# A change to a kernel

A Trainium2 kernel in raw Bass. Each change is traced through the code before it is run; then its result is given, and at the end why.

## The inputs

From the reference program:

~~~python
D_MODEL = 1024
BATCH = 1
SEQ = 512
DEPTH = 2
HEAD_DIM = 64
N_HEADS_TOTAL = D_MODEL // HEAD_DIM
N_HEADS_A = N_HEADS_TOTAL // 4
N_HEADS_B = N_HEADS_TOTAL // 4
N_HEADS_C = N_HEADS_TOTAL // 2
N_KV_C = N_HEADS_C // 4
N_IDX_HEADS = 4
IDX_DIM = HEAD_DIM
TOPK_MAX = 256
WINDOW = 128
BLOCK = 128
ROPE_THETA = 10000.0
NORM_EPS = 1e-6
MIX_WIDTH = N_HEADS_TOTAL * HEAD_DIM
D_FF = -(-8 * D_MODEL // (3 * 256)) * 256
_COLS = (N_HEADS_A * HEAD_DIM, HEAD_DIM, HEAD_DIM,
         N_IDX_HEADS * IDX_DIM, IDX_DIM, N_IDX_HEADS,
         N_HEADS_B * HEAD_DIM, N_HEADS_B * HEAD_DIM, N_HEADS_B * HEAD_DIM,
         N_HEADS_C * HEAD_DIM, N_KV_C * HEAD_DIM, N_KV_C * HEAD_DIM)
IN_COLS = sum(_COLS)
CHUNK = 64
Q_BLOCK = 128
RMS_EPS = 1e-6
SUBLN_EPS = 1e-5
D_MIX = D_MODEL
D_FF_2 = 4 * D_MODEL
DA_WIDTH = D_MIX // 4
DA_V = 64
DA_HEADS = DA_WIDTH // DA_V
DA_QK = DA_V // 2
MLA_WIDTH = D_MIX // 4
MLA_V = 64
MLA_HEADS = MLA_WIDTH // MLA_V
MLA_NOPE = 64
def setup_inputs(seed=0):
    out = dict(first_inputs(seed))
    for name, value in second_inputs(seed + 1).items():
        if name != "x":
            out[name + "_2"] = value
    return out
def setup_inputs(seed=0):
    import zlib
    import numpy as np
    out = dict(_drawn_inputs(seed))
    spreads = {}
    factors = {'ln1': 3.907,
     'ln2': 6.288,
     'qn_a': 8.0,
     'kn_a': 8.0,
     'qn_c': 8.0,
     'kn_c': 8.0,
     'sinks': 22.199,
     'g_out': 5.52,
     'norm_g_2': 16.191,
     'diff_lambda_2': 8.0,
     'diff_subln_g_2': 200.0,
     'mla_q_norm_g_2': 64.0,
     'mla_kv_norm_g_2': 60.127,
     'conv_b_2': 60.176,
     'ssm_norm_g_2': 64.0,
     'b_ada_2': 3.57,
     'a_log_2': 2.69,
     'd_skip_2': 64.0}
    for name, (base, spread) in spreads.items():
        noise = np.random.default_rng([zlib.crc32(name.encode()), seed]).standard_normal(out[name].shape)
        drawn = base * np.exp(spread * noise) if base else spread * noise
        out[name] = jnp.asarray(drawn.astype(out[name].dtype))
    for name, factor in factors.items():
        out[name] = (out[name] * factor).astype(out[name].dtype)
    return out
~~~

## The kernel

This version passes the check below. Parts that the changes do not touch are left out, as marked.

~~~python
import math
from contextlib import ExitStack
import numpy as np
import concourse.bass as bass
from concourse import mybir
F32 = mybir.dt.float32
I32 = mybir.dt.int32
ALU = mybir.AluOpType
ACT = mybir.ActivationFunctionType
AX = mybir.AxisListType
P = 128
SEQ = 512
D = 1024
DEPTH = 2
KT = D // P
QT = SEQ // P
HD = 64
# ... lines 18 to 58 left out
def constants():
    c = np.zeros((P, C_N), np.float32)
    i = np.arange(P)
    c[:, C_IDENT:C_IDENT + P] = np.eye(P)
# ... lines 63 to 66 left out
    c[:, C_STRICTNEG:C_STRICTNEG + P] = np.where(i[:, None] < i[None, :], 0, NEG)
    c[:, C_CAUSALNEG:C_CAUSALNEG + P] = np.where(i[None, :] <= i[:, None], 0, NEG)
    c[:, C_BAND:C_BAND + P] = np.where(i[None, :] > i[:, None], 0, NEG)
    c[:, C_BAND + P:C_BAND + 2 * P] = np.where(i[None, :] <= i[:, None], 0, NEG)
# ... lines 71 to 73 left out
    c[:, C_DELTA:C_DELTA + P] = np.eye(P)
    c[:, C_CHUNK + SEQ - P:C_CHUNK + SEQ] = np.where(i[None, :] // 64 <= i[:, None] // 64, 0, NEG)
    inv = (1.0 / (np.float32(10000.0) ** (np.arange(0, HD, 2, dtype=np.float32) / np.float32(HD)))).astype(np.float32)
    ang = np.arange(SEQ, dtype=np.float32)[None, :] * inv[i % 64 // 2][:, None]
    c[:, C_COS:C_COS + SEQ] = np.cos(ang)
    c[:, C_SIN:C_SIN + SEQ] = np.where(i[:, None] % 2 == 0, -np.sin(ang), np.sin(ang))
# ... lines 80 to 83 left out
    m[:, 8:12] = (i[:, None] // 32) == np.arange(4)[None, :]
# ... lines 85 to 87 left out
    m[:, 12] = np.where(i < HD, 1.0 / 16, 1.0)
    for l in range(DEPTH):
        m[:, 2 + l] = 0.8 - 0.6 * np.exp(-0.3 * l)
    inv2 = (1.0 / (np.float32(10000.0) ** (np.arange(0, 32, 2, dtype=np.float32) / np.float32(32)))).astype(np.float32)
    m[64:96, 4] = inv2[np.arange(32) % 16]
# ... lines 93 to 101 left out
    def after(self, l, k):
        return self.sem, l * self.per + (self.base + k)
# ... lines 104 to 119 left out
        self.turn[group] = t + 1
        b = group[t % len(group)]
        self.where[job] = (b, self.uses[b])
        self.uses[b] += 1
    def bank(self, l, job):
        return self.where[(l,) + job][0]
    def has(self, l, job):
        return (l,) + job in self.where
    def before(self, l, job):
        b, n = self.where[(l,) + job]
        return self.free[b], n
    def ready(self, l, job):
        b, n = self.where[(l,) + job]
        return self.full[b], n + 1
    def taken(self, l, job):
        b, n = self.where[(l,) + job]
        return self.free[b], n + 1
MAIN = (0, 1, 2, 3)
# ... lines 138 to 149 stand in the diff
GROUPS1 = [("c", 4 * kv, 4, i) for kv in range(2) for i in range(QT)]
GROUPS1 += [("a", 0, 4, 0), ("a", 0, 4, 1), ("a", 0, 2, 2), ("a", 2, 2, 2), ("a", 0, 2, 3), ("a", 2, 2, 3)]
NC1 = 2 * QT
def keys_of(group):
    kind, h, nh, i = group
    return list(range(max(i - 1, 0), i + 1)) if kind == "c" else list(range(i + 1))
def chunks_of(group):
    n = group[2] * len(keys_of(group))
    return [(0, min(n, 4))] + ([(4, n)] if n > 4 else [])
def woven(*streams):
    out = []
    for start, end, chunks in streams:
        for n, chunk_ in enumerate(chunks):
            out.append((start + (end - start) * (n + 0.5) / len(chunks), chunk_))
    return [st for _, chunk_ in sorted(out, key=lambda x: x[0]) for st in chunk_]
def group_slots(groups):
    out = []
    for j in range(len(groups) + 3):
        early, late = [], []
        if 0 <= j - 3 < len(groups):
            early.append(("on", groups[j - 3]))
        if j < len(groups):
            early.append(("sc", groups[j]))
        if 0 <= j - 2 < len(groups):
            late.append(("pv", groups[j - 2]))
        if 0 <= j - 1 < len(groups):
            late.append(("tp", groups[j - 1]))
        if 0 <= j - 3 < len(groups):
            late.append(("ot", groups[j - 3]))
        out += [early, late]
    return out
def stick_slots():
    out = []
    for s in range(4 + 4):
        slot = []
        if 0 <= s - 3 < 4:
            slot.append(("bon", s - 3))
        if 0 <= s - 2 < 4:
            slot.append(("bpv", s - 2))
        if s < 4:
            slot += [("bz", s, 0), ("bz", s, 1), ("bl", s)]
        if 0 <= s - 1 < 4:
            slot += [("br", s - 1, 0), ("br", s - 1, 1), ("be", s - 1)]
        if s < 4:
            slot.append(("bs", s))
        if s - 3 in (1, 3):
            slot.append(("bot", (s - 3) // 2))
        out += [[st] for st in slot]
    return out
# ... lines 199 to 231 left out
def ffn_steps(units, wide, when, after):
    o, turn, at = [], 0, None
    for t, u in enumerate(units):
        if when and t == when[-1] + 2:
            o.append(("mb", at))
        o.append(("unit",) + u)
        turn += closes(u)
        if t + 2 < len(units):
            o.append(("S",) + units[t + 2])
        if t in when:
            p = when.index(t)
            o += [("ma", 2 * p), ("ma", 2 * p + 1), ("mt", p)]
        if when and t == when[-1] + 1:
            at = 4 * ((turn + 1) % 2)
            o.append(("mm", at))
        if u[0] == "gu" and u[2] == wide - 1:
            o.append(("turn", u[1]))
        o += after(t)
    return o
def order1(l):
    if l == 0:
        o = [("nq",), ("mg", 0), ("ns", 0)]
        for s in range(1, MOD_FIRST):
            o += [("mg", s), ("mp", s - 1)]
        o += [("mp", MOD_FIRST - 1), ("prep",), ("nh", 0)]
    else:
# ... lines 258 to 292 stand in the diff
    for n in range(KT):
        o += [("wo", 1, n, 1), ("xq", n, 1)] + ([("xa", n - 1, 1)] if n > 1 else [])
        if n == 0:
            o += [("xa", KT - 1, 0)]
        if n == 1:
            o += [("ns", 1, 0), ("nh", 1, 0)]
    o += [("xa", KT - 1, 1), ("early",), ("ns", 1, 1), ("nh", 1, 1), ("tn",)]
    def between(t):
        u = FFN1[t - 1] if t else FFN1[0]
        o = [("xs", 2 * u[2]), ("xs", 2 * u[2] + 1)] if u[0] == "dn" and u[1] == 1 and u[3] == 1 else []
        return o + ([("angles",)] if (l, t) == (DEPTH - 1, len(FFN1) - 3) else [])
    o += ffn_steps(FFN1, 2, PIECE_AT1, between)
    o += [("xs", KT - 2), ("xs", KT - 1)]
    return o
# ... lines 307 to 313 stand in the diff
LAST1[slab_of(1, FFN1[1])] = product(FFN1[1], 2)
LAST1.update({("mod", s): ("mg", s) for s in range(MOD_SLABS) if not MOD_EARLY <= s < MOD_FIRST})
def plan_banks(layers, jobs_of, full, free, base):
    b = Banks(full, free, base)
    for l, steps in enumerate(layers):
        for st in steps:
            for job, group in jobs_of(st):
                b.add((l,) + job, group)
    return b
def unit_jobs(sets, u):
    n = sets.index(u[:3])
    b = 4 * (n % 2)
    return [(product(u, j), (b + j,)) for j in (range(4) if n > 1 else (1, 2))] if opens(u) else []
def early_jobs(sets):
    return [(product(u, j), (4 * n + j,)) for n, u in enumerate(sets[:2]) for j in (0, 3)]
def jobs1(st):
    kind = st[0]
    if kind == "unit":
# ... lines 332 to 334 left out
    if kind == "pj":
        return [(("proj", st[1]), PROJ)] if st[2] == 0 else []
    if kind == "projv":
        return [(st, PROJ)]
    if kind == "wo":
# ... lines 340 to 346 left out
    if kind == "idx":
# ... lines 348 to 352 left out
    if kind == "tp":
        return [(st + (j,), TURN[j:j + 1]) for j in range(len(chunks_of(GROUPS1[st[1]])))]
    if kind == "pss":
        return [(st, OUT)]
    if kind in ("ot", "bot"):
        return [(st, SMALL)]
    if kind in ("mg", "mp"):
# ... lines 360 to 410 left out
def tile2(n):
    return [[("proj", 3)]] if n == 3 else [[("pj", n, 0)], [("pj", n, 1)], [("pj", n, 2)], [("proj", n)]]
def order2(l):
# ... lines 414 to 417 left out
    o += [("projv", 0), ("projv", 1), ("projv", 2), ("projv", 3)]
    o += [st for c in tile2(5) for st in c] + [("conv", 5), ("dt",), ("silu", 0)]
    dense = [c for n in range(4) for c in tile2(n)]
    dense[8] += [("cqss",)]
    dense += [[("kvss",), ("kr",)]]
    dense += [c for n in range(10, 14) for c in tile2(n)]
    dense += [[("silu", 1)]] + [[("mq", h)] for h in range(4)] + [[("mk", h)] for h in range(4)]
    dense += [[("mqr", h)] for h in range(4)] + [[("mv", i)] for i in range(QT)]
# ... lines 426 to 436 left out
    o += woven((0.03, 1.1, dense), (0.1, 0.93, scans))
    slots = group_slots2(range(len(GROUPS2)))
    keys = [c for n in range(14, 18) for c in tile2(n)]
    o += woven((0.01, 1, keys), (-0.15, 0.53, [[("sz",)], [("sn", 0)], [("sn", 1)]]),
               (0.1, 1, [c for slot in slots[:NM2] for c in slot]))
    o += woven((0.25, 1, [[("wo", 0, n)] for n in range(KT)]), (-0.15, 1.07, [c for slot in slots[NM2:] for c in slot]))
    for n in range(KT):
        o += [("wo", 1, n, 0)] + ([("ys", 0, n - 1, 0)] if n else [])
    o += [("wo", 1, 0, 1), ("ys", 0, KT - 1, 0), ("wo", 1, 1, 1), ("ys", 0, 0, 1), ("post", 0, 0)]
    todo = [[("xu", k, 0), ("xq", k, 0)] for k in range(KT)]
    for n in range(2, KT):
        m = KT * (n - 1) // (KT - 2)
        o += [("wo", 1, n, 1), ("ys", 0, n - 1, 1)] + [st for c in todo[KT * (n - 2) // (KT - 2):m] for st in c]
# ... lines 450 to 452 left out
    def sums(t):
        u = FFN2[t - 1] if t else FFN2[0]
        return [(s, 1, n) for s in ("ys", "yg") for n in (2 * u[2], 2 * u[2] + 1)] if u[0] == "dn" and u[1] == 1 and u[3] == 1 else []
    o += ffn_steps(FFN2, 1, PIECE_AT2 if l < DEPTH - 1 else (), sums)
# ... lines 457 to 459 left out
SLABS2 = ([("xbc", 0), ("bv", 0), ("cq", 0), ("z", 0), ("mix", 0), ("aqk", 0)]
          + [("wo", s) for s in range(2)] + ffn_slabs(2))
LAST2 = {("xbc", 0): ("proj", 9), ("bv", 0): ("projv", 3), ("cq", 0): ("proj", 2), ("z", 0): ("proj", 13),
         ("mix", 0): ("mv", 3), ("aqk", 0): ("proj", 17)}
LAST2.update({("wo", 0): ("wo", 0, KT - 1), ("wo", 1): ("wo", 1, KT - 1, 1)})
LAST2.update({slab_of(2, u): product(u, 3) for u in FFN2 if closes(u)})
LAST2[slab_of(2, FFN2[1])] = product(FFN2[1], 2)
WIDTHS = {(1, "mod"): SLAB, (1, "qi"): SLAB, (1, "v"): KT * V_N, (1, "kq"): SLAB, (1, "qa"): SLAB, (1, "qb"): SLAB // 2,
          (1, "wo"): SLAB, (1, "gu"): SLAB, (2, "cq"): SLAB, (2, "bv"): KT * (P + 296), (2, "mix"): 1280,
          (2, "xbc"): SLAB, (2, "z"): SLAB, (2, "aqk"): SLAB, (2, "wo"): SLAB, (2, "gu"): SLAB}
# ... lines 470 to 473 left out
def jobs2(st):
    kind = st[0]
# ... lines 476 to 479 left out
    if kind == "pj":
        return [(("proj", st[1]), PROJ)] if st[2] == 0 else []
    if st == ("proj", 3) or kind in ("projv", "mq", "mk", "mv", "wo"):
        return [(st, PROJ)]
    if kind in ("xd", "G"):
# ... lines 485 to 487 left out
    if kind in ("cqss", "kvss", "kr", "mqr", "dtt"):
        return [(st, OUT + SMALL)]
    if kind in ("sn", "ot"):
# ... lines 491 to 499 left out
    if kind in ("ns", "post"):
# ... lines 501 to 514 left out
for _l in range(DEPTH):
    for _key in ([("mod", s) for s in range(MOD_EARLY)] if _l == 0 else []) + SLABS1:
        ALL_SLABS.append((1, _l) + _key)
        if _l == 0 and _key == ("qb", 0):
# ... lines 519 to 522 left out
class Slabs:
    def __init__(self, block, landed):
        self.landed, self.block = landed, block
        self.at = {key: (n % RING, 16 * (n // RING + 1)) for n, key in enumerate(ALL_SLABS)}
    def slot(self, l, key):
        return self.at[(self.block, l) + key][0]
    def ready(self, l, key):
        slot, count = self.at[(self.block, l) + key]
        return self.landed[slot], count
def build(nc, A, out):
    ctx = ExitStack()
    with ctx:
# ... lines 535 to 545 left out
        SPT = sb("SPT", [P, 6, SEQ])
# ... lines 547 to 595 left out
        def weights(blk, l, u, n):
# ... lines 597 to 608 left out
            sums = [quarters(SPT[:, 3 * (n % 2) + j, 0:P * kp], kp) for j in range(3)]
            return w[:, lo, left], w[:, hi, left], w[:, lo, right], w[:, hi, right], sums
# ... lines 611 to 681 left out
        s1 = dict(
            mod=sig("mod_ready", 1),
            sq=sig("norm_squares", 2 * KT), ha=sig("half_squares_added", 2 * (KT - 1)), rstd=sig("norm_rstd", 3), xn=sig("norm_scaled", 3 * KT),
            h=sig("h_ready", 3 * KT), psq=sig("head_squares", len(NORMED)),
            prs=sig("head_rstd", len(NORMED)), pn=sig("head_normed", len(NORMED)),
            rope=sig("roped", len(ROPED)),
            pa=sig("head_correction", len(NORMED)), pc=sig("roped_cos", len(ROPED)),
# ... lines 689 to 692 left out
            sc=sig("scores_masked", len(GROUPS1)), ex=sig("exp_done", len(GROUPS1)),
            uq=sig("out_squares", len(GROUPS1)), uv=sig("out_mean", len(GROUPS1)), ur=sig("out_rstd", len(GROUPS1)),
            un=sig("out_normed", len(GROUPS1)),
# ... lines 696 to 703 left out
        taken = sem("mod_taken")
# ... lines 705 to 709 left out
        bk1 = plan_banks(STEPS1, jobs1, full, free, [1] * 8)
# ... lines 711 to 731 left out
        def head_turned(l, n):
            k = roped_at[n]
            return halves_turned[k % 2], 32 * (l * (len(ROPED) // 2) + k // 2 + 1)
        def x_ready(l, k):
            return s2["x"].after(l, k + 1)
        normed_at = {n: k for k, n in enumerate(NORMED)}
        roped_at = {n: k for k, n in enumerate(ROPED)}
        pos_in = sem("pos_in")
        @block.sync
        def _(sp):
# ... lines 742 to 751 left out
            for n, (blk, l, kind, s) in enumerate(ALL_SLABS):
                if n >= RING:
                    b0, l0, k0, s0 = ALL_SLABS[n - RING]
                    sp.wait_ge(*(bk1 if b0 == 1 else bk2).ready(l0, (LAST1 if b0 == 1 else LAST2)[(k0, s0)]))
                w = width(blk, kind, s)
                sp.dma_start(slots[:, n % RING, 0:w], A["slabs"][n, :, 0:w]).then_inc(landed[n % RING], 16)
                if n == RING - 1:
                    for j in range(len(EARLY_SLABS)):
                        sp.dma_start(early_slab(j), A["slabs"][len(ALL_SLABS) + j, :, 0:SLAB]).then_inc(early_in[j], 16)
                if n == MOD_EARLY:
                    sp.dma_start(cst[:, 2 * P:C_MISC], A["consts"][:, 2 * P:C_MISC]).then_inc(tables_in, 16)
                if blk == 1:
                    for t in TURNED_BEHIND.get((kind, s), ()):
                        k = roped_at[t]
                        if t in NORMED:
                            sp.wait_ge(*s1["pn"].after(l, normed_at[t] + 1))
                        else:
                            sp.wait_ge(*bk1.taken(l, ("proj", t)))
                        if k >= 2:
# ... lines 771 to 778 stand in the diff
                                             PT[HD - HD * e:P - HD * e, t, :]).then_inc(keys_shared[SHARED.index(t)], 16)
                    for p in BEHIND1.get((kind, s), ()):
                        if p == 0:
                            sp.wait_ge(*bk1.ready(l, ("wo", 1, 0, 0)))
                        if p >= 2:
                            sp.wait_ge(*ma1.after(l, p - 1))
                        piece(l, p)
                elif l < DEPTH - 1:
                    for p in BEHIND2.get((kind, s), ()):
                        if p == 0:
                            sp.wait_ge(*bk2.ready(l, ("wo", 1, 0, 0)))
                        if p >= 2:
                            sp.wait_ge(*ma2.after(l, p - 1))
                        piece(DEPTH + l, p)
            for half in range(2):
                sp.wait_ge(out_ready[half], QT)
                sp.dma_start(out[0].rearrange("(t p) (a n) -> p t a n", p=P, a=2)[:, :, half, :],
                             U[:, 0:8, :].rearrange("p (t a) n -> p t a n", a=2)[:, :, half, :]).then_inc(out_done, 16)
            sp.wait_ge(out_done, 32)
        @block.gpsimd
        def _(pool):
# ... lines 800 to 806 left out
            def slab_sums(blk, l, n):
# ... lines 808 to 813 left out
                elif blk == 1:
                    pool.wait_ge(*bk1.ready(l, ("wo", 1, 0, 0)))
                else:
                    pool.wait_ge(*bk2.ready(l, ("wo", 1, 0, 0)))
# ... lines 818 to 826 left out
            for l in range(DEPTH):
                for st in STEPS1[l]:
# ... lines 829 to 831 left out
                    elif kind == "pss":
# ... lines 833 to 838 left out
                    elif kind == "rope":
# ... lines 840 to 890 left out
        def _(pe):
# ... lines 892 to 990 left out
            for l in range(DEPTH):
                for st in STEPS1[l]:
# ... lines 993 to 1036 left out
                            c = SIDES[st[2]]
                            pe.wait_ge(*s1["ha"].after(l, (KT - 1) * (st[2] + 1)))
                            mm = pe.matmul(dst[:, c], ones, XQ[:, 0, c], start=True, stop=True)
                        elif l:
                            mm = closing_sums(l - 1, dst)
                        else:
                            for k in range(KT):
                                pe.wait_ge(*first1.after(l, k + 1))
                                mm = pe.matmul(dst[:, :], ones, hT[:, k, :], start=(k == 0), stop=(k == KT - 1))
                        mm.then_inc(*done)
                    elif kind == "tables":
                        pe.wait_ge(tables_in, 16)
                    elif kind in ("pj", "proj"):
                        n = st[1]
                        part = st[2] if kind == "pj" else 3
                        name, col = SLAB_OF_TILE[n]
                        key = (name, 0)
                        b = bk1.bank(l, ("proj", n))
# ... lines 1055 to 1061 stand in the diff
                        if part == 3:
                            mm.then_inc(full[b], 1)
                    elif kind == "projv":
                        i = st[1]
                        pe.wait_ge(*sl1.ready(l, ("v", 0)))
                        w8 = ring[:, sl1.slot(l, ("v", 0)), 0:KT * V_N].rearrange("p (k n) -> p k n", k=KT)
                        gemm(dst[:, 0:V_N], lambda k: hT[:, k, P * i:P * i + P], lambda k: w8[:, k, 0:V_N],
                             KT).then_inc(*done)
                    elif kind == "pss":
                        pe.wait_ge(*s1["psq"].after(l, normed_at[st[1]] + 1))
                        pe.matmul(dst[:, :], bd64, sqb[:, normed_at[st[1]] % 2, :], start=True,
# ... lines 1073 to 1079 stand in the diff
                            b = bk1.bank(l, st + (("even", "odd")[j],))
                            pe.matmul(bank[b][:, 0:P * (i + 1)], PT[p, QI + hp, P * i:P * i + P],
                                      PT[p, KI + j, 0:P * (i + 1)], start=True, stop=True).then_inc(full[b], 1)
                    elif kind == "bz":
                        _, h, s = st
                        pe.wait_ge(*bk1.taken(l, ("proj", KB + h // 2)))
                        p = slice(HD * (h % 2), HD * (h % 2) + HD)
                        for kt in (2 * s, 2 * s + 1):
                            b = bk1.bank(l, st + (kt % 2 if s == 0 else 0,))
                            c = 256 if kt == 3 else 0
                            mm = pe.matmul(bank[b][:, c:c + SEQ - P * kt], PT[p, KB + h // 2, P * kt:P * kt + P],
                                           PT[p, QB + h // 2, P * kt:SEQ], start=True, stop=True)
                            if kt != 2:
                                mm.then_inc(full[b], 1)
                    elif kind == "br":
                        _, h, s = st
                        pe.wait_ge(*s1["bsp"].after(l, h + 1))
                        for kt in (2 * s, 2 * s + 1):
                            b = bk1.bank(l, st + (kt % 2 if s == 0 else 0,))
                            c = 256 if kt == 3 else 0
                            for j in range(kt, QT):
                                w = cst[:, C_TRI:C_TRI + P] if j == kt else ones
                                mm = pe.matmul(bank[b][:, c + P * (j - kt):c + SEQ - P * kt], w,
                                               SP[h % 2][:, tri[j]:tri[j + 1]], start=(j == kt), stop=(j == QT - 1))
                            if kt != 2:
                                mm.then_inc(full[b], 1)
# ... lines 1106 to 1112 stand in the diff
                                mm = pe.matmul(dst[:, HD * j:HD * j + HD], Z[h % 2][:, c:c + P],
                                               VT[:, kt, V_B + HD * h:V_B + HD * h + HD], start=(kt == 0), stop=(kt == j))
                        mm.then_inc(*done)
                    elif kind == "bot":
                        hp = st[1]
                        pe.wait_ge(*s1["bn"].after(l, 2 * hp + 2))
                        for i in range(QT):
                            mm = pe.transpose(dst[:, P * i:P * i + P], sqb[:, hp, P * i:P * i + P], ident)
                        mm.then_inc(*done)
                    elif kind == "sc":
                        g = st[1]
                        c, h0, nh, i = GROUPS1[g]
                        ks = keys_of(GROUPS1[g])
                        q, k, g4 = (QC, KC, h0 // 4) if c == "c" else (QA, KI, 1)
                        n = P * len(ks)
                        pe.wait_ge(*s1["rope"].after(l, 1 + max(roped_at[t] for t in (k, q + h0 // 2, q + (h0 + nh) // 2 - 1))))
                        pe.wait_ge(keys_shared[c == "c"], 32 * (l + 1))
                        for h in range(h0, h0 + nh):
                            p = slice(HD * (h % 2), HD * (h % 2) + HD)
                            b = bk1.bank(l, st + (("even", "odd")[h % 2],))
                            at = n * ((h - h0) // 2)
                            mm = pe.matmul(bank[b][:, at:at + n], PT[p, q + h // 2, P * i:P * i + P],
                                           PT[p, k + (g4 != h % 2), P * ks[0]:P * ks[-1] + P], start=True, stop=True)
                            if h >= h0 + nh - 2:
                                mm.then_inc(full[b], 1)
                    elif kind == "tp":
                        g = st[1]
                        c, h0, nh, i = GROUPS1[g]
                        nk = len(keys_of(GROUPS1[g]))
                        pe.wait_ge(*s1["ex"].after(l, g + 1))
                        for part, (a, z) in enumerate(chunks_of(GROUPS1[g])):
                            b = bk1.bank(l, st + (part,))
                            for m in range(a, z):
                                j, hh = m // nh, m % nh
                                mm = pe.transpose(bank[b][:, P * (m - a):P * (m - a) + P],
                                                  rowS[g % 2][:, P * (nk * hh + j):P * (nk * hh + j) + P], ident)
                            mm.then_inc(full[b], 1)
                    elif kind == "pv":
                        g = st[1]
# ... lines 1152 to 1158 stand in the diff
                            for j, kb in enumerate(ks):
                                m = j * nh + hh
                                mm = pe.matmul(dst[:, HD * hh:HD * hh + HD], rowT[g % 2][:, P * m:P * m + P],
                                               VT[:, kb, v:v + HD], start=(j == 0), stop=(j == len(ks) - 1))
                        mm.then_inc(*done)
                    elif kind == "ot":
                        g = st[1]
                        pe.wait_ge(*s1["un"].after(l, g + 1))
                        for t in range(GROUPS1[g][2] // 2):
                            mm = pe.transpose(dst[:, P * t:P * t + P], onat[g % 2][:, P * t:P * t + P], ident)
                        mm.then_inc(*done)
                    elif kind == "wo":
                        s, n = st[1:3]
                        if n == 0 and st[3:] != (1,):
                            for g in range(NC1) if s == 0 else range(NC1, len(GROUPS1)):
                                pe.wait_ge(*bk1.taken(l, ("ot", g)))
                            if s == 1:
                                pe.wait_ge(*bk1.taken(l, ("bot", 0)))
                                pe.wait_ge(*bk1.taken(l, ("bot", 1)))
                        pe.wait_ge(*sl1.ready(l, ("wo", s)))
                        w4 = ring[:, sl1.slot(l, ("wo", s)), :].rearrange("p (k n) -> p k n", k=4)
# ... lines 1180 to 1182 left out
            for l in range(DEPTH):
                for st in STEPS2[l]:
# ... lines 1185 to 1215 left out
                    elif st == ("proj", 3):
                        pe.wait_ge(*bk2.taken(l, ("projv", QT - 1)))
# ... lines 1218 to 1221 left out
                    elif kind in ("pj", "proj"):
# ... lines 1223 to 1229 left out
                        b = bk2.bank(l, ("proj", n))
# ... lines 1231 to 1237 left out
                    elif kind == "projv":
# ... lines 1239 to 1249 left out
                    elif kind in ("kr", "mqr"):
                        t = KR if kind == "kr" else MQ + st[1]
                        pe.wait_ge(*bk2.taken(l, ("proj", 3) if kind == "kr" else ("mq", st[1])))
# ... lines 1253 to 1280 left out
                    elif kind == "sc":
# ... lines 1282 to 1285 left out
                        if c == "m":
                            pe.wait_ge(*s2["mr"].after(l, 5))
                            pe.wait_ge(*bk2.taken(l, ("mk", 3)))
                            for hh in range(nh):
                                b = banks[hh % 2]
                                at = n * (hh // 2)
                                mm = pe.matmul(bank[b][:, at:at + n], U[0:96, MQ + h0 + hh, P * i:P * i + P],
# ... lines 1293 to 1295 left out
                        else:
                            pe.wait_ge(*bk2.taken(l, ("proj", 17)))
# ... lines 1298 to 1363 left out
                    elif kind == "wo":
# ... lines 1365 to 1370 left out
                        pe.wait_ge(*sl2.ready(l, ("wo", s)))
                        w4 = ring[:, sl2.slot(l, ("wo", s)), :].rearrange("p (k n) -> p k n", k=4)
# ... lines 1373 to 1395 left out
        def _(act):
# ... lines 1397 to 1407 left out
            for l in range(DEPTH):
# ... lines 1409 to 1411 left out
                for st in STEPS1[l]:
# ... lines 1413 to 1426 left out
                    elif kind == "xq":
                        _, k, s = st
                        act.wait_ge(*bk1.taken(l, ("wo", 1, k, s)))
# ... lines 1430 to 1442 left out
                    elif kind == "mg":
# ... lines 1444 to 1447 left out
                        if sl == MOD_FIRST:
                            act.wait_ge(*s1["rope"].after(l, len(ROPED)))
# ... lines 1450 to 1452 left out
                    elif kind == "proj":
                        n = st[1]
                        act.wait_ge(*bk1.ready(l, st))
                        if n in NORMED:
                            k = normed_at[n]
                            if k >= 2:
                                act.wait_ge(*bk1.ready(l, ("pss", NORMED[k - 2])))
                            act.activation(sqb[:, k % 2, :], src[:, :], ACT.Square).then_inc(*s1["psq"].up())
                        act.activation(PT[:, n, :], src[:, :], ACT.Copy,
                                       scale=cst[:, C_MISC + 12:C_MISC + 13] if n == KI else 1.0).then_inc(*freed)
                    elif kind == "projv":
                        act.wait_ge(*bk1.ready(l, st))
                        act.activation(VT[:, st[1], 0:V_N], src[:, 0:V_N], ACT.Copy).then_inc(*freed)
                    elif kind == "pss":
# ... lines 1467 to 1478 left out
                    elif kind == "idx":
                        _, i, hp = st
                        n = P * (i + 1)
                        if (i, hp) != (1, 0):
                            act.wait_ge(*s1["ru"].after(l, 2 * (i - 1) + hp - 1 if hp else 2 * (i - 1)) if 2 * (i - 1) + hp >= 2
                                        else s1["rl"].after(l, 1))
                        for j in range(2):
                            b = bk1.bank(l, st + (("even", "odd")[j],))
                            act.wait_ge(full[b], bk1.ready(l, st + (("even", "odd")[j],))[1])
                            act.activation(relu[:, 2 * hp + j, 0:n], bank[b][:, 0:n], ACT.Relu).then_inc(free[b], 1)
# ... lines 1489 to 1511 left out
                    elif kind == "bpv":
# ... lines 1513 to 1516 left out
                        else:
                            act.wait_ge(*s1["pn"].after(l, len(NORMED)))
                        at = sqb[:, h // 2, :].rearrange("p (j d) -> p j d", j=4)[:, :, HD * (h % 2):HD * (h % 2) + HD]
                        act.activation(at, src[:, 0:HALF].rearrange("p (j d) -> p j d", j=4), ACT.Copy).then_inc(*freed)
                        act.wait_ge(*bk1.taken(l, st))
                        act.activation(rb[:, h % 2, 0:HALF].rearrange("p (j d) -> p j d", j=4), at, ACT.Square).then_inc(
# ... lines 1523 to 1535 left out
                    elif kind == "sc":
                        g = st[1]
                        c, h0, nh, i = GROUPS1[g]
                        n = P * len(keys_of(GROUPS1[g]))
# ... lines 1540 to 1547 left out
                    elif kind == "tp":
# ... lines 1549 to 1551 left out
                        for part, (a, z) in enumerate(chunks_of(GROUPS1[g])):
# ... lines 1553 to 1556 left out
                    elif kind == "pv":
                        g = st[1]
                        n = HD * GROUPS1[g][2]
# ... lines 1560 to 1566 left out
                    elif kind == "on":
                        g = st[1]
                        nh = GROUPS1[g][2]
# ... lines 1570 to 1574 left out
                    elif kind == "ot":
                        g = st[1]
                        c, h0, nh, i = GROUPS1[g]
# ... lines 1578 to 1603 left out
            for l in range(DEPTH):
# ... lines 1605 to 1627 left out
                for st in STEPS2[l]:
# ... lines 1629 to 1640 left out
                    elif kind == "xq":
                        _, k, s = st
                        act.wait_ge(*s2["xh"].after(l, KT * s + k + 1))
                        act.wait_ge(*bk2.ready(l, ("wo", 1, KT - 1, s)))
# ... lines 1645 to 1657 left out
                    elif kind == "proj":
# ... lines 1659 to 1664 left out
                    elif kind == "projv":
# ... lines 1666 to 1690 left out
                    elif kind == "silu":
# ... lines 1692 to 1695 left out
                        else:
                            for t in range(4):
                                act.wait_ge(*bk2.taken(l, ("proj", 10 + t)))
# ... lines 1699 to 1776 left out
                    elif kind == "wo" and st[1] == 0:
# ... lines 1778 to 1818 left out
        def _(dve):
# ... lines 1820 to 1911 left out
            for l in range(DEPTH):
# ... lines 1913 to 1918 left out
                for st in STEPS1[l]:
# ... lines 1920 to 2016 left out
                    elif kind == "pss":
                        n = st[1]
                        k = normed_at[n]
                        dve.wait_ge(*s1["prs"].after(l, k + 1))
                        g = {KI: V_KNA, QA: V_QNA, QA + 1: V_QNA, KC: V_KNC}.get(n, V_QNC)
                        p = slice(HD, P) if n == KI else slice(0, P)
                        t = PT[p, n, :]
                        link(dve.scalar_tensor_tensor(t, t, vec[p, g:g + 1], rb[p, k % 2, :], ALU.mult, ALU.mult))
                        dve.wait_ge(*s1["pa"].after(l, k + 1))
                        dve.scalar_tensor_tensor(t, nw[p, k % 2, :], 1.5, t, ALU.add, ALU.mult).then_inc(*s1["pn"].up())
                    elif kind == "rope":
                        n = st[1]
                        dve.wait_ge(*head_turned(l, n))
                        if roped_at[n]:
                            dve.wait_ge(*s1["rope"].after(l, roped_at[n]))
                        link(dve.tensor_tensor(tmp[:, 0, :], tab[:, roped_at[n] % 2, :], cst[:, C_SIN:C_SIN + SEQ],
                                               ALU.mult))
                        dve.wait_ge(*s1["pc"].after(l, roped_at[n] + 1))
                        dve.tensor_tensor(PT[:, n, :], PT[:, n, :], tmp[:, 0, :], ALU.add).then_inc(
                            *s1["rope"].up())
                    elif kind == "idx":
# ... lines 2038 to 2046 stand in the diff
                            w = VT[:, i, V_WI + 2 * hp + j:V_WI + 2 * hp + j + 1]
                            if hp == j == 0:
                                link(dve.tensor_scalar(to, r, w, None, ALU.mult))
                            else:
                                link(dve.scalar_tensor_tensor(to, r, w, to, ALU.mult, ALU.add))
                        dve.sem_inc(*s1["ru"].up())
                        if hp == 1:
                            d = sel[:, i, P * i:P * i + P]
                            link(dve.tensor_tensor(d, d, cst[:, C_CAUSALNEG:C_CAUSALNEG + P], ALU.add))
                    elif kind == "topk":
                        i = st[1]
                        s = sel[:, i, 0:P * (i + 1)]
                        link(dve.max(m8[:, :], s))
                        link(dve.match_replace(s, m8[:, :], s, TAKEN))
                    elif kind == "seldone":
                        s = sel[:, st[1], 0:P * (st[1] + 1)]
                        link(dve.tensor_scalar(s, s, 0.99 * TAKEN, NEG, ALU.is_gt, ALU.mult))
                    elif kind == "bl":
# ... lines 2065 to 2097 left out
                    elif kind == "bon":
# ... lines 2099 to 2102 left out
                        at = sqb[:, h // 2, :].rearrange("p (j d) -> p j d", j=4)[:, :, HD * (h % 2):HD * (h % 2) + HD]
                        dve.tensor_tensor(at, at, sb_[:, 4:8].unsqueeze(2).broadcast_to([P, 4, HD]), ALU.mult).then_inc(
                            *s1["bn"].up())
                    elif kind == "sc":
                        g = st[1]
                        c, h0, nh, i = GROUPS1[g]
                        n = P * len(keys_of(GROUPS1[g]))
# ... lines 2110 to 2114 left out
                        if g >= 2:
                            for part in range(len(chunks_of(GROUPS1[g - 2]))):
                                dve.wait_ge(*bk1.ready(l, ("tp", g - 2, part)))
                        for hh in range(nh):
                            job = st + (("even", "odd")[hh % 2],)
                            b = bk1.bank(l, job)
                            at = n * (hh // 2)
                            if hh < 2:
                                dve.wait_ge(*bk1.ready(l, job))
                            ins = dve.tensor_tensor_reduce(rowS[g % 2][:, n * hh:n * hh + n], bank[b][:, at:at + n], mask, 1.0,
# ... lines 2125 to 2135 left out
                    elif kind == "pv":
                        g = st[1]
                        c, h0, nh, i = GROUPS1[g]
# ... lines 2139 to 2148 left out
                    elif kind == "on":
                        g = st[1]
                        nh = GROUPS1[g][2]
# ... lines 2152 to 2157 left out
                    elif kind == "wo":
# ... lines 2159 to 2166 left out
            for l in range(DEPTH):
# ... lines 2168 to 2170 left out
                for st in STEPS2[l]:
# ... lines 2172 to 2252 left out
                    elif kind == "dt":
                        for i in range(QT):
                            dve.wait_ge(*bk2.taken(l, ("projv", i)))
# ... lines 2256 to 2269 left out
                    elif kind == "conv":
                        t = st[1]
                        dve.wait_ge(*bk2.taken(l, ("proj", t if t >= 4 else t + 6)))
# ... lines 2273 to 2282 left out
                    elif kind == "sc":
# ... lines 2284 to 2291 left out
                        if c == "m":
                            for hh in range(nh):
                                job = st + (("even", "odd")[hh % 2],)
                                b = bk2.bank(l, job)
                                at = n * (hh // 2)
                                if hh < 2:
                                    dve.wait_ge(*bk2.ready(l, job))
                                ins = dve.tensor_tensor_reduce(rowS[g % 2][:, n * hh:n * hh + n], bank[b][:, at:at + n],
# ... lines 2300 to 2363 left out
                    elif kind == "wo" and st[1] == 1:
# ... lines 2365 to 2367 left out
                        dve.wait_ge(*bk2.taken(l, ("wo", 0, n)))
# ... lines 2369 to 2425 left out
            for i in range(QT):
                b = 2 * i + 1
                dve.wait_ge(full[b], final[b] + 1)
                dve.tensor_copy(U[:, b, :], bank[b][:, :]).then_inc(out_ready[1], 1)
        for x in [*s1.values(), *s2.values()]:
            x.check(DEPTH)
def tiled(w):
    return np.ascontiguousarray(w.reshape(w.shape[0] // P, P, w.shape[1]).transpose(1, 0, 2)).reshape(P, -1)
def down_slab(w, pairs, m):
    rows = [2 * p for p in pairs] + [2 * p + 1 for p in pairs]
    w = w[:, 256 * m:256 * m + 256].reshape(-1, P, 256)[rows]
    return np.ascontiguousarray(w.transpose(1, 0, 2)).reshape(P, -1)
def slab(inputs, blk, l, kind, s):
    def cols(name, *spans):
        return tiled(np.concatenate([inputs[name][l][:, a:b] for a, b in spans], axis=1))
    if kind == "mod":
        return tiled(inputs["w_mod"][l][:, 512 * s:512 * s + 512])
    def heads(w):
# ... lines 2444 to 2459 stand in the diff
            both = np.concatenate([inputs["w_gate"][l][:, 256 * s:256 * s + 256], inputs["w_up"][l][:, 256 * s:256 * s + 256]],
                                  axis=1)
            return tiled(both)
        return down_slab(inputs["w_down"][l], HALF1[s[0]], s[1])
    if kind == "cq":
        return cols("w_in_2", (768, 1152), (2336, 2464))
    if kind == "bv":
        return np.concatenate([cols("w_in_2", (2208, 2336)), cols("w_in_2", (512, 768), (2464, 2472), (1152, 1184))], axis=1)
    if kind == "mix":
        return np.concatenate([cols("w_uq_2", (0, 384)), cols("w_ukv_2", (0, 512))], axis=1)
    if kind == "xbc":
        return cols("w_in_2", (1696, 2208))
    if kind == "z":
        return cols("w_in_2", (1184, 1696))
    if kind == "aqk":
        return cols("w_in_2", (0, 512))
    if kind == "wo":
        return tiled(inputs["w_out_2"][l][512 - 512 * s:1024 - 512 * s])
    if kind == "gu":
        return cols("w_up_2", (512 * s, 512 * s + 512))
    return down_slab(inputs["w_down_2"][l], HALF2[s[0]], s[1])
def small_vectors(inputs):
    def by_part(v):
        return v.reshape(-1, P).T
    out = np.zeros((P, S_N), np.float32)
# ... lines 2485 to 2489 left out
    for l in range(DEPTH):
# ... lines 2491 to 2510 left out
        v[:, W_LI] = 0.8 - 0.6 * np.exp(-0.3 * l)
        v[:, W_LAM:W_LAM + 128] = inputs["diff_lambda_2"][l].reshape(1, 128)
    return out
def kernel(**inputs):
    import concourse.bacc as bacc
    from concourse.bass_utils import run_bass_kernel_spmd
    inputs = {name: np.asarray(value) for name, value in inputs.items()}
    slabs = np.zeros((len(ALL_SLABS) + len(EARLY_SLABS), P, SLOT), np.float32)
    for n, (blk, l, kind, s) in enumerate(ALL_SLABS + EARLY_SLABS):
        slabs[n, :, 0:width(blk, kind, s)] = slab(inputs, blk, l, kind, s)
    later = [inputs["w_mod"][1], inputs["w_ada_2"][0], inputs["w_ada_2"][1]]
    pieces = np.stack([np.stack([tiled(w[:, PIECE * p:PIECE * p + PIECE]) for p in range(PIECES)]) for w in later])
    arrays = {"in_x": np.ascontiguousarray(inputs["x"]), "in_slabs": slabs, "in_mod_pieces": pieces,
              "in_small": small_vectors(inputs), "in_consts": constants(),
              "in_positions_2": np.ascontiguousarray(inputs["positions_2"])}
# ... lines 2526 to 2531 left out
~~~

## The check

Each version is built for the chip and then run in the instruction-level simulator with its race detector on. The run must end, and the outputs must be finite and agree with the reference within bounds. A version can fail by a data race, a semaphore race, a deadlock, NaN or inf, wrong values, a read of memory that it has not written, or a refusal by the build. The simulator fills memory that was never written with NaN and refuses most reads of bytes that still belong to an earlier tile.

## Change 1, to the kernel above

~~~diff
--- before.py
+++ after.py
@@ -138,12 +138,13 @@
 SIDE = (4, 5, 6, 7)
 PROJ, ROWS, TURN, OUT, SMALL = (0, 1), (2, 3), (4, 5), (6,), (7,)
 QI, KI, KA, QA, QB, KB, KC, QC = 0, 2, 3, 4, 6, 8, 10, 12
-TILES1 = (0, 1, 2, 10, 12, 13, 14, 15, 4, 5, 6, 7, 8, 9)
+TILES1 = (2, 0, 1, 10, 12, 13, 14, 15, 4, 5, 6, 7, 8, 9)
+V_ORDER = (1, 2, 3, 0)
 NT1 = len(TILES1)
 ROPED = [n for n in TILES1 if n not in (6, 7, 8, 9)]
 NORMED = [n for n in ROPED if n > 1]
 SHARED = (KI, KC)
-TURNED_BEHIND = {("v", 0): ROPED[:2], ("kq", 0): ROPED[2:3], ("qa", 0): ROPED[3:6], ("qb", 0): ROPED[6:]}
+TURNED_BEHIND = {("v", 0): ROPED[:3], ("kq", 0): ROPED[3:4], ("qa", 0): ROPED[4:7], ("qb", 0): ROPED[7:]}
 PAIRED = [i // 2 + HD // 2 * (i % 2) for i in range(HD)]
 SLAB_OF_TILE = {n: (("qi", "kq", "qa", "qb")[k // 4], k % 4) for k, n in enumerate(TILES1)}
 V_A, V_WI, V_B, V_C, V_N = 0, 64, 68, 324, 452
@@ -258,35 +259,36 @@
         o = [("prep",), ("ns", 0), ("nh", 0)]
     rounds = [[("topk", i, r)] for i in range(1, QT) for r in range(TOPK // 8)]
     def tile(m):
-        sums = [("pss", TILES1[m - 1])] if 0 <= m - 1 < NT1 and TILES1[m - 1] in NORMED else []
+        sums = [("pss", TILES1[m - 1])] if 0 <= m - 1 < NT1 and TILES1[m - 1] in NORMED and m != 4 else []
         rope = [("rope", TILES1[m - 2])] if 0 <= m - 2 < NT1 and TILES1[m - 2] in ROPED and m != 4 else []
         if m >= NT1:
             return [sums + rope]
         n = TILES1[m]
         return [[("pj", n, 0)], [("pj", n, 1)] + sums, [("pj", n, 2)], [("proj", n)] + rope]
-    for m in range(6):
-        if (l, m) == (0, 2):
+    for m in range(4):
+        if (l, m) == (0, 1):
             o.append(("tables",))
         o += [st for part in tile(m) for st in part]
-        if m == 3:
-            o += [("rope", KI)] + [("projv", i) for i in range(QT)]
-        if m >= 3:
-            o += [("idx", m - 2, hp) for hp in range(2)]
-        if m >= 4:
-            o += [st for chunk_ in rounds[:8] for st in chunk_]
-            rounds = rounds[8:]
+        if m == 2:
+            o += [("projv", V_ORDER[0])]
+    o += [("rope", TILES1[2])]
+    for i in range(1, QT):
+        o += [("idx", i, hp) for hp in range(2)] + [("projv", V_ORDER[i])]
+        o += [st for chunk_ in rounds[3 * i - 3:3 * i] for st in chunk_]
+        if i == 1:
+            o += [("pss", KC)]
+    rounds = rounds[9:] + [[("seldone", i)] for i in range(1, QT)]
     dense = []
-    for m in range(6, NT1 + 2):
+    for m in range(4, NT1 + 2):
         dense += tile(m)
-    o += woven((-0.03, 0.92, dense), (0.37, 1.01, group_slots(range(NC1))),
-               (0, 1.15, rounds + [[("seldone", i)] for i in range(1, QT)]))
     mods = []
     if l == 0:
         for s in range(MOD_FIRST, MOD_SLABS):
             mods += [[("mg", s)], [("mp", s)]]
         mods.append([("modb",)])
-    o += woven((0, 0.96, stick_slots()), (0.08, 0.95, group_slots(range(NC1, len(GROUPS1)))),
-               (0, 0.55, mods), (0.55 if l == 0 else 0.1, 1, [[("wo", 0, n)] for n in range(KT)]))
+    o += woven((-0.01, 0.48, dense), (0.2, 0.95, group_slots(range(len(GROUPS1)))), (0, 0.2, rounds[:18]),
+               (0.2, 0.5, rounds[18:]), (0.5, 0.96, stick_slots()), (0.45, 0.74, mods),
+               (0.74 if l == 0 else 0.68, 1.02, [[("wo", 0, n)] for n in range(KT)]))
     for n in range(KT):
         o += [("wo", 1, n, 0), ("xq", n, 0)] + ([("xa", n - 1, 0)] if n > 1 else [])
     o += [("S",) + FFN1[0], ("S",) + FFN1[1]]
@@ -307,7 +309,7 @@
 STEPS1 = [order1(l) for l in range(DEPTH)]
 SLABS1 = ([("qi", 0), ("v", 0), ("kq", 0), ("qa", 0), ("qb", 0)]
           + [("wo", s) for s in range(2)] + ffn_slabs(1))
-LAST1 = {("qi", 0): ("proj", 10), ("v", 0): ("projv", 3), ("kq", 0): ("proj", 15), ("qa", 0): ("proj", 7),
+LAST1 = {("qi", 0): ("proj", 10), ("v", 0): ("projv", V_ORDER[-1]), ("kq", 0): ("proj", 15), ("qa", 0): ("proj", 7),
          ("qb", 0): ("proj", 9)}
 LAST1.update({("wo", 0): ("wo", 0, KT - 1), ("wo", 1): ("wo", 1, KT - 1, 1)})
 LAST1.update({slab_of(1, u): product(u, 3) for u in FFN1 if closes(u)})
@@ -771,8 +773,8 @@
                             sp.wait_ge(*s1["rope"].after(l, k - 1))
                         for e in range(2):
                             sp.dma_start(tab[e:P:2, k % 2, :], PT[1 - e:P:2, t, :]).then_inc(halves_turned[k % 2], 16)
-                        if k in (roped_at[KI], roped_at[KC] + 1):
-                            t = SHARED[k != roped_at[KI]]
+                        if k in (roped_at[KI] + 1, roped_at[KC] + 1):
+                            t = SHARED[k != roped_at[KI] + 1]
                             sp.wait_ge(*s1["rope"].after(l, roped_at[t] + 1))
                             for e in range(2):
                                 sp.dma_start(PT[HD * e:HD * e + HD, t + 1, :],
@@ -1055,7 +1057,7 @@
                         pe.wait_ge(*sl1.ready(l, key))
                         w8 = quarters(ring[:, sl1.slot(l, key), 0:WIDTHS[(1, name)]], KT)
                         for k in (2 * part, 2 * part + 1):
-                            if n == 0:
+                            if n == TILES1[0]:
                                 pe.wait_ge(*s1["h"].after(l, k + 1))
                             mm = pe.matmul(bank[b][:, :], w8[:, k, P * col:P * col + P], hT[:, k, :], start=(k == 0),
                                            stop=(k == KT - 1))
@@ -1073,7 +1075,7 @@
                                   stop=True).then_inc(*done)
                     elif kind == "idx":
                         _, i, hp = st
-                        pe.wait_ge(*s1["rope"].after(l, roped_at[KI] + 1))
+                        pe.wait_ge(*s1["rope"].after(l, roped_at[QI + 1] + 1))
                         pe.wait_ge(keys_shared[0], 32 * (l + 1))
                         for j in range(2):
                             p = slice(HD * j, HD * j + HD)
@@ -1106,7 +1108,7 @@
                     elif kind == "bpv":
                         h = st[1]
                         pe.wait_ge(*s1["ba"].after(l, h + 1))
-                        pe.wait_ge(*bk1.taken(l, ("projv", QT - 1)))
+                        pe.wait_ge(*bk1.taken(l, ("projv", V_ORDER[-1])))
                         for j in range(QT):
                             for kt in range(j + 1):
                                 c = tri[kt] + P * (j - kt)
@@ -1152,7 +1154,7 @@
                         c, h0, nh, i = GROUPS1[g]
                         ks = keys_of(GROUPS1[g])
                         v = V_C + HD * (h0 // 4) if c == "c" else V_A
-                        pe.wait_ge(*bk1.taken(l, ("projv", QT - 1)))
+                        pe.wait_ge(*bk1.taken(l, ("projv", V_ORDER[-1])))
                         for part in range(len(chunks_of(GROUPS1[g]))):
                             pe.wait_ge(*bk1.taken(l, ("tp", g, part)))
                         for hh in range(nh):
@@ -2038,9 +2040,8 @@
                         _, i, hp = st
                         n = P * (i + 1)
                         dve.wait_ge(*s1["rl"].after(l, 2 * (i - 1) + hp + 1))
-                        if i == 1 and hp == 0:
-                            for j in range(QT):
-                                dve.wait_ge(*bk1.taken(l, ("projv", j)))
+                        if hp == 0:
+                            dve.wait_ge(*bk1.taken(l, ("projv", i)))
                         to = sel[:, i, 0:n]
                         for j in range(2):
                             r = relu[:, 2 * hp + j, 0:n]
@@ -2444,16 +2445,16 @@
         return w.reshape(w.shape[0], -1, HD)[:, :, PAIRED].reshape(w.shape)
     if blk == 1:
         w = inputs["w_in"][l]
-        if kind == "qi":
-            return tiled(heads(np.concatenate([w[:, 384:704], w[:, 256:320], w[:, 1988:2116]], axis=1)))
+        def tile_columns(n):
+            at = {0: 384, 1: 512, 2: 640, 4: 0, 5: 128, 6: 708, 7: 836, 8: 964, 9: 1092, 10: 1988,
+                  12: 1476, 13: 1604, 14: 1732, 15: 1860}[n]
+            if n == KI:
+                return heads(np.concatenate([w[:, at:at + HD], w[:, 256:320]], axis=1))
+            return heads(w[:, at:at + P]) if n in ROPED else w[:, at:at + P]
+        if kind in ("qi", "kq", "qa", "qb"):
+            return tiled(np.concatenate([tile_columns(n) for n in TILES1 if SLAB_OF_TILE[n][0] == kind], axis=1))
         if kind == "v":
             return cols("w_in", (320, 384), (704, 708), (1220, 1476), (2116, 2244))
-        if kind == "kq":
-            return tiled(heads(w[:, 1476:1988]))
-        if kind == "qa":
-            return tiled(np.concatenate([heads(w[:, 0:256]), w[:, 708:964]], axis=1))
-        if kind == "qb":
-            return cols("w_in", (964, 1220))
         if kind == "wo":
             return tiled(inputs["w_o"][l][512 - 512 * s:1024 - 512 * s])
         if kind == "gu":
~~~

### Trace

1. The hunks in order.
 - `TILES1` starts 2, 0, 1, 10. `V_ORDER` = (1, 2, 3, 0) is new. `TURNED_BEHIND` moves its slices of `ROPED`.
 - `order1`: `pss` of KC leaves tile 4, the four early tiles, projv, idx and topk steps are re-ordered, and one weave replaces two.
 - `LAST1` for `v` names projv 0.
 - Sync queue: the KI copy moves from k = `roped_at[KI]` to `roped_at[KI] + 1`.
 - PE: the `h` wait moves to `TILES1[0]`; `idx` waits for the rope of `QI + 1`; `bpv` and `pv` wait for `V_ORDER[-1]`.
 - DVE `idx` waits for projv i only.
 - Host: `tile_columns` builds the four qkv slabs.

2. Lists by hand. `ROPED` = 2, 0, 1, 10, 12, 13, 14, 15, 4, 5, so `roped_at[KI]` = 0, KC = 3, QI+1 = 2. `NORMED` = 2, 10, 12, 13, 14, 15, 4, 5. The slabs hold qi: 2, 0, 1, 10; kq: 12 to 15; qa: 4 to 7; qb: 8, 9. The last readers 10, 15, 7 and 9 in `LAST1` therefore remain right.

3. Host columns. The old qi was 384:704, 256:320, 1988:2116. The new tiles are 640:704 with 256:320, then 384:512, 512:640, then 1988:2116: the same tile contents, rearranged in the new column order. Tiles 12 to 15 cover 1476:1988; 4 and 5 cover 0:256; 6 to 9 cover 708:1220 without `heads`, being outside `ROPED`. `heads` permutes within 64 columns, so tile-wise use matches. Widths remain 512, and 256 for qb. Values agree.

4. Emission counts. Tile 1 emits pss 2; tile 2 rope 2; tile 3 rope 0; an explicit step rope 1; i = 1 gives pss 10. Tile 4 suppresses both pss 10 and rope 1. Tile 5 gives pss 12 and rope 10, and so on to rope 5 in tile 11. Each appears once, in `ROPED` and `NORMED` order, so `after(l, roped_at + 1)` and `normed_at + 1` name the intended increments. Could the count check fail? Ten ropes, eight pss and six idx remain.

5. Tables. The `tables` step precedes tile 1, where pss 2 reads `bd64` on PE. Rope 2 comes in tile 2. The sync queue issues the table DMA at `n == MOD_EARLY`, before v's waits. Waits of other engines for `tables_in` are in left-out lines. KI's scale at `C_MISC + 12` is outside that DMA's range.

6. Tile 2 now runs first on hT. `if n == TILES1[0]` puts the eight `h` waits before its eight matmuls. Tiles 0, 1, 10 and projv follow on PE, whose matmuls run in program order according to the Trainium skill's page on TensorE; the waits cover them.

7. Sync queue by hand, and possible deadlock.
 - Behind v: t = 2, k = 0, waits pn 1 and fills `tab[0]`. t = 0, k = 1, waits proj 0 taken, fills `tab[1]`, then k equals `roped_at[KI] + 1`, so t = KI and rope ≥ 1 is awaited. Rope 2 needs `tab[0]`, already issued, and tiles 0 to 2 from qi, already landed. No cycle.
 - t = 1, k = 2, waits rope ≥ 1 before refilling `tab[0]`: rope 2 read it. Correct slot.
 - Behind kq: t = 10, k = 3, waits pn 2 and rope ≥ 2. DVE's pss 10 follows idx 1, which needs only the KI copy and projv 1, both earlier.
 - Behind qa: t = 12, k = 4, waits pn 3 and rope ≥ 3; then SHARED[1] = KC waits rope ≥ 4. Rope 10 is in tile 5 and its `tab[1]` is issued. t = 14, k = 6, needs rope ≥ 5, from tile 6. PE needs qb only at tile 12.
 - Last, t = 5, k = 9, needs rope ≥ 8.
 Each `halves_turned` slot rises by 32 per refill, with the next refill held by rope k − 1.

8. idx operands. PE reads PT[0], PT[1], PT[2] and PT[3]. Rope ≥ 3 covers 2, 0 and 1, and `keys_shared[0]` ≥ 32(l + 1) covers PT[3], filled after rope of KI. DVE idx i reads `VT[:, i, V_WI...]`. Steps give projv 1 before idx 1, projv 2 before idx 2, projv 3 before idx 3, with `bk1.taken(l, ("projv", i))` at hp = 0; hp = 1 follows on DVE. Is projv 0 needed by idx? No, since i starts at 1.

9. V readers. PE order of projv is 1, 2, 3, 0, so v's slot is released on the true last product. `pv` and `bpv` wait for projv 0 taken; ScalarE made the other three copies earlier on its strict FIFO queue, the same reliance as before on the last copy.

10. topk. i = 1, 2, 3 each take three rounds, all of `topk` 1 provided a row has at least nine rounds (`TOPK` is not printed). DVE reaches them after idx 1. The remainder starts after idx 3. `seldone` ends the stream by 0.5; the first a-group score, g = 8, lies at 0.2 + 0.75·16.5/34 = 0.564. The mask is therefore complete in DVE order.

11. Weave against dense. Dense has 42 parts from −0.01 to 0.48. Rope 13 is part 15, at 0.171; the first c score is at 0.211. Rope 15 is part 23, 0.264; g = 4 is at 0.388. Rope 5 is part 31, 0.358; a groups come later. PE also waits on rope counts. Sticks begin after 0.5, after proj 9 at 0.451, so the `pn` wait of `bpv` still follows every pss.

12. Mods begin at 0.45. The ScalarE wait for all ten ropes at `MOD_FIRST` needs rope 5, at 0.358; it does not wait on a later step. Does a mod product open inside proj 9's accumulation? With 17 to 25 chunks the first lies at 0.456 to 0.459, after 0.451. Wo 0 starts at 0.7575 (0.701 in layer 1), after c's last `ot` at slot 21, 0.674. No step waits for one emitted later.

13. Bank plan. `plan_banks` walks the new step lists, so full and free counts follow every engine's order. Scratch rows use parity of g, and g runs on unbroken from c to a; `if g >= 2` in the DVE score step holds across g = 8. The c groups now overlap the sticks, where a groups already did. Guards in left-out lines (rb, nw, `bl`) cannot be confirmed, but their order relative to pss and rope does not invert.

14. Forecast: nothing traced fails. The riskiest access is PE idx reading PT[0], PT[1] and the copied PT[3]; it is closed by `s1["rope"].after(l, roped_at[QI + 1] + 1)` with `keys_shared[0]`. The remaining doubt is a hidden buffer guard under the new overlap of c groups, mods and sticks.

Verdict before the run: it passes the check (chance of passing: 77 in 100).

### Result

The version passed the check. It also gave the right result on a Trainium2 chip.

## Why change 1 passed

A near version deadlocked:

~~~text
DeadlockException: Deadlock detected!
simulate(): machine quiescent with 19 timeline(s) still parked — deadlock:
  core 0 I-1156: parked on SemWait { wait: SyncWait { sync_type: semaphore, id: 167, ant_name: Some("stick_difference"), wait_mode: sem_ge_imm, wait_value: Some(6), wait_reg: None }, receive_overhead_ns: 35 }
  core 0 I-12706: parked on SemWait { wait: SyncWait { sync_type: semaphore, id: 102, ant_name: Some("bank_full2"), wait_mode: sem_ge_imm, wait_value: Some(61), wait_reg: None }, receive_overhead_ns: 8 }
[cut]
~~~

From that version to this one:

~~~diff
--- before.py
+++ after.py
@@ -289,5 +289,5 @@
     o += woven((-0.01, 0.48, dense), (0.2, 0.95, group_slots(range(len(GROUPS1)))), (0, 0.2, rounds[:18]),
                (0.2, 0.5, rounds[18:]), (0.5, 0.96, stick_slots()), (0.45, 0.74, mods),
-               (0.72 if l == 0 else 0.64, 1, [[("wo", 0, n)] for n in range(KT)]))
+               (0.74 if l == 0 else 0.68, 1.02, [[("wo", 0, n)] for n in range(KT)]))
     for n in range(KT):
         o += [("wo", 1, n, 0), ("xq", n, 0)] + ([("xa", n - 1, 0)] if n > 1 else [])
~~~

The easiest break is the last stream of the new weave. Before its first product, PE waits `for g in range(NC1)` on `bk1.taken(l, ("ot", g))`, so all eight c groups must have had their `ot` emitted before `("wo", 0, 0)`. PE itself issues those transposes in program order, so a later `ot` could never run.

`group_slots(range(len(GROUPS1)))` gives 34 chunks from 0.2 to 0.95. The `ot` of group 7 is chunk 21, counted from 0, at 0.2 + 0.75·21.5/34 = 0.674. With `(0.74 if l == 0 else 0.68, 1.02, ...)` the first product sits at 0.7575 in layer 0 and 0.701 in layer 1, both later.

The near version's `(0.72 if l == 0 else 0.64, 1, ...)` gives 0.7375 and 0.6625. Layer 0 is in order; in layer 1 the product comes before the `ot` that it awaits, and PE stops. The message shows waits on `stick_difference` 6 and `bank_full2` 61. It does not name the `ot` wait, so these are likely engines starved behind PE. The rule comes from the code: one in-order queue must not wait for a step emitted later on it.

The trace in hindsight. Step 12 decided it: its 0.7575, 0.701 and 0.674 all recount correctly, and they are the margin the near version lacked in layer 1. Step 7 is false where it says idx 1 "needs only the KI copy and projv 1": PE also waits for rope ≥ 3, so the turned halves of tiles 0 and 1 are needed too. Those are issued behind v, earlier on the sync queue, so no cycle follows. Step 12's "17 to 25 chunks" is a guess, since `MOD_SLABS` is not printed. Step 10's condition on `TOPK`, step 5's other `tables_in` waits and step 13's buffer guards rested on left-out lines; the pass settles them for the simulated run.

To carry over. When streams are merged by fractional positions into one in-order engine's step list, compute for each layer the position of the first step that waits and of the last step that it waits for, and check that the latter is emitted first.
